# A change to a kernel

A Trainium2 kernel in raw Bass. Each change is traced through the code before it is run; then its result is given, and at the end why.

## The inputs

From the reference program:

~~~python
D_MODEL = 1024
BATCH = 1
SEQ = 1024
DEPTH = 2
GRID_W = 64
CTX_LEN = 256
HEAD_DIM = 64
ROPE_THETA = 10000.0
NORM_EPS = 1e-6
Q_BLOCK = 128
A_HEADS = 4
A_KV_HEADS = 2
B_HEADS = 4
B_QK_DIM = 32
B_V_DIM = 2 * B_QK_DIM
C_HEADS = 8
C_HEAD = 64
C_WIDTH = C_HEADS * C_HEAD
C_DECAY_LORA = 64
C_ICL_LORA = 64
C_GATE_LORA = 128
N_DIR = 2
C_GN_EPS = 64e-5
A_Q = A_HEADS * HEAD_DIM
A_KV = A_KV_HEADS * HEAD_DIM
B_Q = B_HEADS * 2 * B_QK_DIM
B_V = B_HEADS * B_V_DIM
C_SLICE = 3 * C_WIDTH + N_DIR * C_DECAY_LORA + N_DIR * C_ICL_LORA + C_GATE_LORA
IN_SPLITS = (A_Q, A_Q + A_KV, A_Q + 2 * A_KV, A_Q + 2 * A_KV + B_Q, A_Q + 2 * A_KV + 2 * B_Q, A_Q + 2 * A_KV + 2 * B_Q + B_V)
IN_WIDTH = A_Q + 2 * A_KV + 2 * B_Q + B_V + C_SLICE
MIX_WIDTH = A_HEADS * HEAD_DIM + B_HEADS * B_V_DIM + C_WIDTH
N_GROUPS = 4
EXPERTS_PER_GROUP = 8
N_EXPERTS = N_GROUPS * EXPERTS_PER_GROUP
TOP_K = 2
EXPERT_FF = 512
EXPERT_BLOCK = 128
~~~

The reference program's inputs, by name, type and shape:

~~~text
x: float32 [1, 1024, 1024]
c: float32 [1, 1024]
ctx: float32 [1, 256, 1024]
c_ctx: float32 [1024]
w_mod: float32 [2, 1024, 6144]
b_mod: float32 [2, 6144]
g_mix: float32 [2, 1024]
g_ffn: float32 [2, 1024]
w_in: float32 [2, 1024, 3200]
a_q_gain: float32 [2, 64]
a_k_gain: float32 [2, 64]
b_lq1: float32 [2, 32]
b_lk1: float32 [2, 32]
b_lq2: float32 [2, 32]
b_lk2: float32 [2, 32]
b_subln: float32 [2, 64]
c_mu: float32 [2, 1920]
c_w0: float32 [2, 2, 512]
c_w2: float32 [2, 2, 64, 512]
c_a0: float32 [2, 2, 512]
c_a2: float32 [2, 2, 64, 512]
c_g2: float32 [2, 128, 512]
c_k_k: float32 [2, 512]
c_k_a: float32 [2, 512]
c_r_k: float32 [2, 8, 64]
c_ln_w: float32 [2, 512]
c_ln_b: float32 [2, 512]
w_out: float32 [2, 1024, 1024]
r_w_group: float32 [2, 1024, 4]
r_b_group: float32 [2, 4]
r_w_expert: float32 [2, 1024, 32]
r_b_expert: float32 [2, 32]
e_w1: float32 [2, 32, 1024, 512]
e_w3: float32 [2, 32, 1024, 512]
e_w2: float32 [2, 32, 512, 1024]
g_final: float32 [1024]
~~~

## The kernel

This version passes the check below. Parts that the changes do not touch are left out, as marked.

~~~python
from contextlib import ExitStack, contextmanager
import numpy as np
import concourse.bass as bass
from concourse import mybir
F32 = mybir.dt.float32
I32 = mybir.dt.int32
U32 = mybir.dt.uint32
ALU = mybir.AluOpType
ACT = mybir.ActivationFunctionType
AX = mybir.AxisListType
ds = bass.ds
P = 128
D = 1024
DT = D // P
DEPTH = 2
# ... lines 16 to 18 left out
NT = TOK // P
CT = CTX // P
# ... lines 21 to 26 left out
CW = 512
# ... lines 28 to 50 left out
C = 64
# ... lines 52 to 63 left out
def phase(nc, carried=()):
    sems = list(carried)
    with ExitStack() as ctx:
        def sb(name, shape, dt=F32):
            return ctx.enter_context(nc.sbuf_tensor(nc_name(name), shape, dt))
        def sem(name):
            s = nc.alloc_semaphore(nc_name(name))
            sems.append(s)
            return s
# ... lines 73 to 93 left out
    cb, sb = table(32)
# ... lines 95 to 98 left out
    before = [i[:, None] < i[None, :], i[:, None] > i[None, :]]
# ... lines 100 to 120 left out
class Net:
    def __init__(self, nc, ins, out):
        self.ins = ins
        self.out = out
        self.table = {}
        self.x = nc.dram_tensor("s_x", [TOK, D], F32).ap()
        self.mod = nc.dram_tensor("s_mod", [DEPTH, 2, 6 * D], F32).ap()
        self.hT = nc.dram_tensor("s_hT", [NT, P, D], F32).ap()
        self.qkT = nc.dram_tensor("s_qkT", [A_Q + A_KV + 2 * B_Q, TOK], F32).ap()
        self.v = nc.dram_tensor("s_v", [TOK, A_KV + B_V], F32).ap()
        self.y = nc.dram_tensor("s_y", [TOK, D], F32).ap()
        self.scan = nc.dram_tensor("s_scan", [TOK, 9 * CW], F32).ap()
        self.gb = nc.dram_tensor("s_gb", [TOK, 2 * CW], F32).ap()
# ... lines 134 to 200 stand in the diff
QK_W = A_Q + A_KV + 2 * B_Q
QB = QK_W // P
V_W = A_KV + B_V
CHUNK = 480
C_CHUNKS = [(n, CHUNK) for n in range(0, CS, CHUNK)]
A_CHUNKS = [(n, min(CHUNK, ATT - n)) for n in range(0, ATT, CHUNK)]
def heads_of(ap, n=CH):
    return ap.rearrange("p (h d) -> p h d", d=HD)
def input_projection_phase(nc, net, ps, layer):
    ins = net.ins
    LAST = 2 * NT
    SHIFTED = ((0, 112), (112, P - 1))
    with phase(nc) as (sb, sem):
# ... lines 214 to 216 left out
        G, S = sb("G", [P, D]), sb("S", [P, D])
        if FUSE:
            GA, ya, yb = sb("GA", [P, D]), sb("ya", [P, D]), sb("yb", [P, D])
        ga_in, y_in, x_sum, x_st = (sem(n) for n in ("ga_in", "y_in", "x_sum", "x_st"))
        x, h = sb("x", [P, D]), sb("h", [P, D])
# ... lines 222 to 246 left out
        w_in = [sem(f"w_in{c}") for c in range(len(C_CHUNKS))]
# ... lines 248 to 254 left out
        w_ps, a_ps, g_ps, w_added, a_added, g_done, sig_done, l_done = (
            sem(n) for n in ("w_ps", "a_ps", "g_ps", "w_added", "a_added", "g_done", "sig_done", "l_done"))
        ss_done, kroot_done, kka_done, rr_done, kd_done, kd_sum_done, rks_done, bonus_done = (
            sem(n) for n in ("ss_done", "kroot_done", "kka_done", "rr_done", "kd_done", "kd_sum_done", "rks_done",
                             "bonus_done"))
        rv_st, outs_st, gb_st = [sem(f"rv_st{b}") for b in range(2)], sem("outs_st"), sem("gb_st")
        rope_in, v_st = [sem(f"rope_in{b}") for b in range(2)], [sem(f"v_st{b}") for b in range(3)]
        qmean_done, qroot_done, qa_done, b_step, qb_done, qk_ps, qk_done = (
            sem(n) for n in ("qmean_done", "qroot_done", "qa_done", "b_step", "qb_done", "qk_ps", "qk_done"))
        qk_st = [sem(f"qk_st{b}") for b in range(2)]
        no_r = sem("no_r")
        bc = lambda name: ins[name][layer].partition_broadcast(P)
# ... lines 267 to 272 stand in the diff
            return C_CHUNKS if i < NT else A_CHUNKS
        def runs(i, c):
            c0, n = chunks(i)[c]
            if layer < DEPTH - 1 or i % NT >= CT:
                return [(c0, c0 + n)]
            wanted = [(CW, CS)] if i < NT else [(A_Q, A_Q + 2 * A_KV), (A_Q + 2 * A_KV + B_Q, ATT)]
            return [(max(a, c0), min(b, c0 + n)) for a, b in wanted if a < c0 + n and b > c0]
        def chunks_through(i, c):
            return (sum(bool(runs(t, k)) for t in range(i) for k in range(len(chunks(t))))
                    + sum(bool(runs(i, k)) for k in range(c + 1)))
        def chunks_before(i):
# ... lines 284 to 286 left out
        with nc.Block() as block:
            @block.sync
            def _(sp):
# ... lines 290 to 296 left out
                def load_mod(j):
                    m = net.mod[layer][j]
                    if FUSE:
                        at = net.mod[layer - 1][j][5 * D:6 * D]
                        sp.dma_start(GA[:], at.partition_broadcast(P)).then_inc(ga_in, 16)
                    sp.dma_start(G[:], m[D:2 * D].partition_broadcast(P)).then_inc(g_in[j], 16)
                    sp.dma_start(S[:], m[0:D].partition_broadcast(P)).then_inc(g_in[j], 16)
                def load_w(src, c, at, n):
                    cols = ins["w_in"][layer].rearrange("(t p) n -> p t n", p=P)[:, :, at + src:at + src + n]
                    sp.dma_start(w[:, c, :, 0:n], cols).then_inc(w_in[c], 16)
# ... lines 307 to 312 left out
                consts = [(mu, bc("c_mu")), (w2, ins["c_w2"][layer].rearrange("z r c -> (z r) c")),
                          (a2, ins["c_a2"][layer].rearrange("z r c -> (z r) c")), (g2, ins["c_g2"][layer]),
                          (w0, bc("c_w0")), (a0, bc("c_a0")), (kk_g, bc("c_k_k")), (ka_g, bc("c_k_a")),
                          (rk_g, ins["c_r_k"][layer].rearrange("h d -> (h d)").partition_broadcast(P))]
# ... lines 317 to 374 left out
                for i in range(-1, LAST + 2):
# ... lines 376 to 403 left out
                    if i == -1:
                        for buf, src in consts:
                            sp.dma_start(buf[:], src).then_inc(c_in, 16)
                        for at, n, name in ((0, 4, "a_q_gain"), (4, 2, "a_k_gain")):
                            rep = bc(name).unsqueeze(1).broadcast_to([P, n, HD])
                            sp.dma_start(gains[:, at:at + n, :], rep).then_inc(gains_in, 16)
# ... lines 410 to 419 left out
            def _(pool):
                def gather(t):
                    if t > 0:
                        pool.wait_ge(x_sum, t)
                    for j, y in enumerate((ya, yb)):
                        pool.indirect_dma_start(y[:], None, net.ye,
                                                bass.IndirectOffsetOnAxis(net.row[:, t, j:j + 1], 0)
                                                ).then_inc(y_in, 16)
                if FUSE:
                    gather(0)
                pool.memset(minus_half[:], -0.5).then_inc(half_set, 1)
                if layer == DEPTH - 1:
                    for b in range(CT):
# ... lines 433 to 438 stand in the diff
                        last = j in (CT - 1, NT - 1)
                        pool.wait_ge(po_done, chunks_before(j + 1 if last else j + 2))
                        pool.wait_ge(prev_in[j % 2], 48 * (j // 2 + 1))
                        for a, b in SHIFTED:
                            pool.dma_start(pf[j % 2][a:b, :], po[j % 3][a + 1:b + 1, :], accum_op=ALU.add
                                           ).then_inc(next_in, 16)
                        after = ins["k_zero"] if last else po[(j + 1) % 3][0:1, :]
                        pool.dma_start(pf[j % 2][P - 1:P, :], after, accum_op=ALU.add).then_inc(next_in, 16)
                    if FUSE and i + 2 < NT:
                        gather(i + 2)
                    if i + 1 < NT:
# ... lines 450 to 472 left out
                    if a is not None:
# ... lines 474 to 477 left out
                        if a >= CT:
                            RB = slice(A_Q + A_KV, QK_W)
# ... lines 480 to 482 left out
                            n0 = (a - CT) * 3
                            pool.wait_ge(rope_in[a % 2], 16 * ((a - CT) // 2 + 1))
                            if a > CT:
                                pool.wait_ge(qb_done, a - CT)
                            for n in range(2):
                                pool.tensor_tensor(t4[:, :, n, :], x4[:, :, 1 - n, :], s4[:, :, n, :], ALU.mult
                                                   ).then_inc(b_step, 1)
                            pool.wait_ge(b_step, n0 + 2)
                            pool.tensor_tensor(qk[:, B], qk[:, B], rope[:, 0, RB], ALU.mult).then_inc(b_step, 1)
                            pool.wait_ge(b_step, n0 + 3)
# ... lines 493 to 498 stand in the diff
                    if c >= len(chunks(i)) or not 0 <= i < LAST:
                        return
                    c0 = chunks(i)[c][0]
                    if c == 0 and i >= 3:
                        if i - 3 < NT:
                            act.wait_ge(pf_done, i - 2)
                            if i - 2 < NT:
                                act.wait_ge(prev_in[i % 2], 48 * ((i - 2) // 2 + 1))
                        else:
                            act.wait_ge(v_st[i % 3], 32 * len([k for k in range(NT, i - 2) if k % 3 == i % 3]))
# ... lines 509 to 515 left out
                def step(i):
# ... lines 517 to 543 left out
                    if is_tile(j):
                        act.wait_ge(w_added, j + 1)
                        act.wait_ge(a_added, j + 1)
                        act.activation(pre[:], pre[:], ACT.Sigmoid).then_inc(sig_done, 1)
                        if j > 0:
                            act.wait_ge(outs_st, 64 * j)
                        act.wait_ge(sig_done, j + 1)
# ... lines 551 to 558 left out
                    if a is not None:
# ... lines 560 to 571 left out
            def _(dve):
# ... lines 573 to 581 left out
                    dve.drain()
                    dve.scalar_tensor_tensor(ya[:], yb[:], gate[1], ya[:], ALU.mult, ALU.add)
                    dve.drain()
                    if t in (0, CT):
                        dve.wait_ge(ga_in, 16 if t < CT else 32)
                    dve.tensor_tensor(ya[:], ya[:], GA[:], ALU.mult)
                    dve.drain()
                    dve.wait_ge(x_in, 16 * (t + 1))
                    dve.tensor_tensor(x[:], x[:], ya[:], ALU.add).then_inc(x_sum, 1)
                if FUSE:
                    add_experts(0)
# ... lines 593 to 598 stand in the diff
                    dve.tensor_scalar(small[:, 1:2], small[:, 0:1], 1.0 / D, EPS, ALU.mult, ALU.add
                                      ).then_inc(mean_done, 1)
                def norm_row(i):
                    t = i + 1
                    dve.wait_ge(root_done, t + 1)
                    dve.scalar_tensor_tensor(h[:], x[:], small[:, 3:4], G[:], ALU.mult, ALU.mult
                                             ).then_inc(x_used, 1)
                    dve.drain()
                    dve.tensor_tensor(h[:], h[:], S[:], ALU.add).then_inc(h_done, 1)
                def mix(j, part, done):
                    f, cur = pf[j % 2][:, part], po[j % 3][:, part]
# ... lines 610 to 624 left out
                def gates(j):
# ... lines 626 to 628 left out
                    dve.tensor_tensor(pre[:, 0:2, :], ps[:, 6:8, :], w0[:], ALU.add).then_inc(w_added, 1)
                    dve.wait_ge(a_ps, j + 1)
                    dve.tensor_tensor(pre[:, 2:4, :], ps[:, 4:6, :], a0[:], ALU.add).then_inc(a_added, 1)
                def directions(j):
# ... lines 633 to 638 left out
                    dve.wait_ge(sig_done, j + 1)
# ... lines 640 to 683 left out
                        dve.drain()
                        dve.tensor_tensor(qk[:, A], qk[:, A], rope[:, 0, A], ALU.mult)
                        dve.drain()
                        last = dve.tensor_tensor(qk[:, A], qk[:, A], turned[:, A], ALU.add)
                    last.then_inc(qa_done, 1)
                for i in range(-1, LAST + 1):
                    if i + 1 < NT:
                        scale_row(i)
                    if is_tile(i - 3):
                        directions(i - 3)
                    if i == CT - 1:
# ... lines 695 to 700 stand in the diff
                        mix(i - 2, LOW, low_done)
                        mix(i - 2, MAIN, pf_done)
                        key_norm(i - 2)
                    if is_tile(i - 3):
                        bonus(i - 3)
                    if is_tile(i - 2):
                        gates(i - 2)
                    if FUSE and i + 2 < NT:
                        add_experts(i + 2)
                    a = attn_tile(i)
                    if a is not None:
# ... lines 712 to 714 left out
            def _(pe):
                pe.wait_ge(ident_in, 16)
                def project(i, c):
# ... lines 718 to 726 left out
                    if i in (0, CT, NT):
                        pe.wait_ge(w_in[c], 32 if i == NT else 16)
# ... lines 729 to 735 left out
                def turn_rows(t):
# ... lines 737 to 741 left out
                    for b in range(2):
                        for n in range(4):
                            at = (4 * b + n) * P
                            tr = pe.transpose(ps[:, 4 + b, n * P:(n + 1) * P], h[:, at:at + P], ident[:])
                        tr.then_inc(hT_ps, 1)
                def turn_low(j):
                    pe.wait_ge(low_done, j + 1)
                    if j > 0:
                        pe.wait_ge(g_done, j)
                    for n in range(3):
                        at = 3 * CW + n * P
                        tr = pe.transpose(ps[:, 6, n * P:(n + 1) * P], pf[j % 2][:, at:at + P], ident[:])
                    tr.then_inc(lt_ps, 1)
                def lora(j, i):
                    if j == 0:
                        pe.wait_ge(c_in, 16 * 9)
# ... lines 758 to 763 stand in the diff
                    mm.then_inc(w_ps, 1)
                    if i + 1 < NT:
                        pe.wait_ge(hT_done, 2 * (i + 2))
                    if j > 0:
                        pe.wait_ge(a_added, j)
                    for z in range(NZ):
                        q = slice(64 * z, 64 * z + 64)
                        mm = pe.matmul(ps[:, 4 + z, :], lt[q, 1, :], a2[q, :], start=True, stop=True)
                    mm.then_inc(a_ps, 1)
                def gate(j):
                    pe.wait_ge(w_added, j + 1)
                    pe.matmul(ps[:, 6, :], lt[:, 2, :], g2[:], start=True, stop=True).then_inc(g_ps, 1)
                def turn_queries(a):
                    pe.wait_ge(qa_done, a + 1)
                    if a >= CT:
                        pe.wait_ge(qb_done, a - CT + 1)
                    if a > 0:
                        pe.wait_ge(qk_done, 2 * a)
                    pe.wait_ge(a_added, NT)
                    qk = po[(NT + a) % 3]
                    at = [0, 128, 512, 640, 256, 768, 896]
                    for n, c0 in enumerate(at):
# ... lines 786 to 793 stand in the diff
                    if is_tile(i - 2):
                        turn_low(i - 2)
                    project(i, 2)
                    if is_tile(i - 2):
                        lora(i - 2, i)
                    project(i, 3)
                    if is_tile(i - 2):
                        gate(i - 2)
                    a = attn_tile(i)
                    if a is not None:
                        turn_queries(a)
HEADS = 8
GROUPS = 4
# ... lines 807 to 810 left out
def attention_phase(nc, net, ps, layer):
    ins = net.ins
# ... lines 813 to 816 left out
    with phase(nc) as (sb, sem):
# ... lines 818 to 848 left out
        y_mean, y_root, y_done, stored = sem("y_mean"), sem("y_root"), sem("y_done"), sem("stored")
        SCORE = [ps[:, 3 * s:3 * s + 3, :].rearrange("p b n -> p (b n)") for s in range(2)]
        def tiles(eng, n, tile):
# ... lines 852 to 854 left out
            with eng.Fori(0, (n - 2) // 2) as q:
# ... lines 856 to 886 left out
        def load_queries(eng, pt, i, par):
            k = pt.tiles(i)
            if not isinstance(k, int) or k >= 2:
                eng.wait_ge(scores, (k - 1) * MAPS)
# ... lines 891 to 893 left out
            for r in range(2):
                eng.dma_start(qs[par][HD * r:HD * r + HD, 0:GROUPS, :], qa).then_inc(q_in[par], 16)
            for r in range(3):
                eng.dma_start(qs[par][32 * r:32 * r + 32, GROUPS:, :], qb).then_inc(q_in[par], 16)
        with nc.Block() as block:
            @block.sync
            def _(sp):
# ... lines 901 to 909 left out
                sp.sem_inc(stored, 16)
                for n, pt in enumerate(PARTS):
                    def store(i):
                        sp.wait_ge(y_done, pt.tiles(i) + 1)
                        sp.dma_start(rows(net.y, i * P + pt.r0)[:, 0:512], yo[:]).then_inc(stored, 16)
                    def tile(i, par, first, last, nth):
# ... lines 916 to 927 left out
                        if not first:
                            store(i - 1)
                        if last:
                            store(i)
                    tiles(sp, pt.n, tile)
                sp.wait_ge(stored, (n_tiles + 1) * 16)
            @block.gpsimd
            def _(pool):
                for j, src in enumerate(("b_lq1", "b_lq2", "b_lk1", "b_lk2")):
                    pool.dma_start(lam_in[:, j, :], ins[src][layer].partition_broadcast(P)).then_inc(c_in, 16)
                gain = ins["b_subln"][layer].partition_broadcast(P).unsqueeze(1).broadcast_to([P, 4, HD])
# ... lines 939 to 955 left out
            def _(act):
# ... lines 957 to 960 left out
                for pt in PARTS:
                    def exp(i, par, n):
# ... lines 963 to 966 left out
                        act.activation(dst[:, 0:pt.keys], SCORE[n % 2][:, 0:pt.keys], ACT.Exp, bias=nm[:, m:m + 1],
# ... lines 968 to 973 left out
                    def tile(i, par, first, last, nth):
                        for g in range(GROUPS + last):
                            if not first or g > 0:
                                for c in range(1, pt.nc):
                                    at = pt.a_place(first and g == 1, g - 1) + c if g > 0 else pt.nc + c
                                    take(i, g - 1, 0, c, pt.bank(par, first, g - 1, at))
# ... lines 980 to 990 left out
            def _(dve):
# ... lines 992 to 999 left out
                for pt in PARTS:
# ... lines 1001 to 1020 left out
                    def finish(i, par, bank):
# ... lines 1022 to 1028 left out
                        dve.wait_ge(stored, (k + 1) * 16)
# ... lines 1030 to 1067 left out
            def _(pe):
                pe.wait_ge(ident_in, 16)
                for pt in PARTS:
                    def fill(i, par, n, nth):
# ... lines 1072 to 1080 left out
                        for c, k0 in enumerate(range(0, pt.keys, 512)):
                            w = min(512, pt.keys - k0)
                            if r == 0:
                                at, q, kb = slice(64 * (c % 2), 64 * (c % 2) + 64), g, g // 2
                            else:
                                at, q = slice(32 * c, 32 * c + 32), GROUPS + 2 * g + (r - 1)
                                kb = 2 + 2 * g + (r - 1)
                            mm = pe.matmul(SCORE[n % 2][:, k0:k0 + w], qs[par][at, q, :], KT[at, kb, k0:k0 + w],
                                           start=True, stop=True)
                        mm.then_inc(scores, 1)
                    def turn_chunk(i, g, kind, c, bank):
# ... lines 1092 to 1096 left out
                        src = p_b0[g % 2] if kind else p_a
                        for t in range(n):
                            tr = pe.transpose(ps[:, bank, t * P:(t + 1) * P],
                                              src[:, (t0 + t) * P:(t0 + t + 1) * P], ident[:])
                        tr.then_inc(chunk_ps, 1)
                    def weigh(i, g, bank):
                        pe.wait_ge(pT_done, pt.turn(i, g, 1, pt.nc - 1) + 1)
                        for t in range(pt.kt):
                            for kind in range(2):
                                v0 = A_KV + HD * (g % GROUPS) if kind else HD * (g % GROUPS // 2)
                                src = pT_b if kind else pT_a[g % 2]
                                mm = pe.matmul(ps[HD * kind:HD * kind + HD, bank, 0:P], V[:, t, v0:v0 + HD],
                                               src[:, t * P:(t + 1) * P], start=(t == 0), stop=(t == pt.kt - 1),
# ... lines 1110 to 1177 left out
class ScanInputs:
    PAIR = 2
    HALF = (slice(0, C), slice(C, P))
    def __init__(self, nc, net, layer):
        self.nc, self.net, self.layer, self.sems, self.room = nc, net, layer, [], ExitStack()
        def sb(name, shape):
            return self.room.enter_context(nc.sbuf_tensor(nc_name(name), shape, F32))
        def sem(name):
            self.sems.append(nc.alloc_semaphore(nc_name(name)))
            return self.sems[-1]
# ... lines 1188 to 1199 left out
        ins, half = self.net.ins, self.HALF
# ... lines 1201 to 1207 left out
    def load_chunk(self, sp, i, j, lat):
        half = self.HALF
        for z in range(NZ):
            src = self.net.scan[ds(self.row_of(i, j, z, lat), C), :]
            for dst, c0 in ((self.lw[half[z], j, :], SCAN_L + z * CW),
# ... lines 1213 to 1215 left out
                sp.dma_start(dst, src[:, c0:c0 + CW]).then_inc(self.in_sem[j], 16)
    def load_v(self, sp, i, par, lat):
        for j in range(self.PAIR):
            for z in range(NZ):
                src = self.net.scan[ds(self.row_of(i, j, z, lat), C), :]
                sp.dma_start(self.vu[par][self.HALF[1 - z], j, z].rearrange("p h c -> p (h c)"),
                             src[:, SCAN_V:SCAN_V + CW]).then_inc(self.v_in[par], 16)
# ... lines 1223 to 1228 left out
def reserve_scan(nc, net, ps, layer):
    net.ahead = ExitStack()
    net.w_out = net.ahead.enter_context(nc.sbuf_tensor(nc_name("w_out"), [P, DT, D], F32))
    net.w_route = net.ahead.enter_context(nc.sbuf_tensor(nc_name("w_route"), [P, DT, NG + NE], F32))
    net.first = ScanInputs(nc, net, layer)
def scan_phase(nc, net, ps, layer):
    ins = net.ins
    PAIR = 2
# ... lines 1237 to 1240 left out
    with phase(nc, net.first.sems) as (sb, sem):
# ... lines 1242 to 1263 left out
        stored = [sem("stored%d" % j) for j in range(PAIR)]
# ... lines 1265 to 1272 left out
        half = (slice(0, C), slice(C, P))
# ... lines 1274 to 1286 left out
        with nc.Block() as block:
            @block.sync
            def _(sp):
# ... lines 1290 to 1299 left out
                def store(i, lat):
                    if i < SILENT:
                        return
                    for j in range(PAIR):
                        sp.wait_ge(out_done, outs_before(i) * 2 + (j + 1))
                        for z in range(NZ):
                            sp.dma_start(net.yd[z][ds(row_of(i, j, z, lat), C), :], yo[half[z], j, :]
                                         ).then_inc(stored[j], 16)
# ... lines 1308 to 1313 left out
                for i in range(1, PAIRS - 1):
                    load(i + 1, i + 1 >= NL)
                    store(i - 1, i - 1 >= NL)
                    load_v(i + 1, (i + 1) % 2, i + 1 >= NL)
                store(PAIRS - 2, True)
                store(PAIRS - 1, True)
                sp.wait_ge(ahead_in, 48)
                for j in range(PAIR):
                    sp.wait_ge(stored[j], 32 * outs_before(PAIRS))
            @block.gpsimd
            def _(pool):
# ... lines 1325 to 1327 left out
                def load_tables():
                    for name in ("ident", "before", "before_e", "token", "e_col"):
                        pool.dma_start(net.table[name][:], ins["k_" + name]).then_inc(k_in, 16)
                    for name in ("rev", "e_row", "m_row", "iota"):
                        pool.dma_start(net.table[name][:], ins["k_" + name].partition_broadcast(P)).then_inc(k_in, 16)
                    pool.dma_start(net.table["j_row"][:], ins["k_j_row"].partition_broadcast(1)).then_inc(k_in, 16)
                    for l in range(DEPTH):
                        br = net.table["br"][:, l]
                        pool.dma_start(br[:, 0:NG], ins["r_b_group"][l].partition_broadcast(P)).then_inc(k_in, 16)
                        pool.dma_start(br[:, NG:], ins["r_b_expert"][l].partition_broadcast(P)).then_inc(k_in, 16)
                        pool.dma_start(net.table["pos_row"][:, l], ins["k_pos"][l].partition_broadcast(NE)
                                       ).then_inc(k_in, 16)
                        pool.dma_start(net.table["room_row"][:, l], ins["k_room"][l].partition_broadcast(NE)
# ... lines 1341 to 1355 left out
                free = [(b, c) for b in range(min(BLOCKS), NB) for c in range(D // CW)] if layer == 0 else []
# ... lines 1357 to 1371 left out
            def _(act):
                act.wait_ge(c_in, 128)
                def step(i, ahead, behind, par):
# ... lines 1375 to 1407 left out
                    def take_out(j):
# ... lines 1409 to 1411 left out
                        if outs_before(i - 1) > 0:
                            act.wait_ge(stored[j], outs_before(i - 1) * 32)
# ... lines 1414 to 1540 left out
            def _(pe):
                pe.wait_ge(c_in, 128)
                pe.wait_ge(ones_set, 2)
                def step(i, ahead, behind, par):
# ... lines 1545 to 1564 left out
                    def turn(j):
                        for kind, src in enumerate((rat, kbt[par])):
# ... lines 1567 to 1571 left out
                            for h in range(CH):
                                tr = pe.transpose(ps[:, 2 * kind + h // 4, (h % 4) * P:(h % 4 + 1) * P],
                                                  src[:, j, h].rearrange("p z d -> p (z d)"), ident[:])
# ... lines 1575 to 1706 left out
def mix_output_phase(nc, net, ps, layer):
    ins = net.ins
# ... lines 1709 to 1712 left out
    NW, QC = 512, 4
    GROUP_AT = [2, 5, 8] if layer < DEPTH - 1 else []
    strip = lambda c: slice(32 * c, 32 * c + 2)
    with phase(nc) as (sb, sem):
# ... lines 1717 to 1719 left out
        gain = sb("gain", [P, D])
        GA, G, S = sb("GA", [P, 2, D]), sb("G", [P, 2, D]), sb("S", [P, 2, D])
        y = [sb(f"y{b}", [P, D]) for b in range(2)]
        y1, y2 = [sb(f"y1{b}", [P, CW]) for b in range(2)], [sb(f"y2{b}", [P, CW]) for b in range(2)]
        gb = [sb(f"gb{b}", [P, 2, CW]) for b in range(2)]
        x, f = [sb(f"x{b}", [P, D]) for b in range(2)], [sb(f"f{b}", [P, D]) for b in range(2)]
        ysq, xg, fs = sb("ysq", [P, CW]), sb("xg", [P, D]), sb("fs", [P, D])
        yT, fT = sb("yT", [P, DT, P]), sb("fT", [P, DT, P])
        st, small = sb("st", [P, 5, CH]), sb("small", [P, 4])
        if GROUP_AT:
            w_mod = sb("w_mod", [P, DT, QC * NW])
            bias, res = sb("bias", [P, len(GROUP_AT), NW]), sb("res", [P, len(GROUP_AT), NW])
        bias_clear, bias_in, w_mod_in, mod_ps, mod_added, mod_stored = (
            sem(s) for s in ("bias_clear", "bias_in", "w_mod_in", "mod_ps", "mod_added", "mod_stored"))
# ... lines 1734 to 1746 left out
        with nc.Block() as block:
            @block.sync
            def _(sp):
# ... lines 1750 to 1761 left out
                def load_x(t):
                    b = t % 2
                    seg, at = ("ctx", T0 + t) if cond(t) else ("lat", T0 + t - CT)
# ... lines 1765 to 1767 left out
                    sp.dma_start(x[b][:], stream_rows(net, layer, seg, at)).then_inc(x_in[b], 16)
# ... lines 1769 to 1777 left out
            def _(pool):
                bc = lambda ap: ap.partition_broadcast(P)
                pool.dma_start(lnw[:], bc(ins["c_ln_w"][layer])).then_inc(ln_in, 16)
                pool.dma_start(lnb[:], bc(ins["c_ln_b"][layer])).then_inc(ln_in, 16)
                for j in reversed(range(conds)):
                    pool.dma_start(GA[:, j, :], bc(net.mod[layer][j][2 * D:3 * D])).then_inc(mod_in, 16)
                pool.dma_start(gain[:], bc(ins["g_ffn"][layer])).then_inc(mod_in, 16)
                for j in reversed(range(conds)):
                    pool.dma_start(G[:, j, :], bc(net.mod[layer][j][4 * D:5 * D])).then_inc(mod_in, 16)
                    pool.dma_start(S[:, j, :], bc(net.mod[layer][j][3 * D:4 * D])).then_inc(mod_in, 16)
                def load_group(g):
                    cols = slice(g * QC * NW, (g + 1) * QC * NW)
                    src = ins["w_mod"][layer + 1].rearrange("(p t) n -> p t n", t=DT)[:, :, cols]
                    pool.dma_start(w_mod[:], src).then_inc(w_mod_in, 16)
                def store_group(g):
                    for c in range(QC):
                        at = (g * QC + c) * NW
                        pool.dma_start(net.mod[layer + 1][:, at:at + NW], res[strip(c), g, :]).then_inc(mod_stored, 16)
                if GROUP_AT:
                    load_group(0)
                    pool.memset(bias[:], 0.0).then_inc(bias_clear, 1)
                    pool.wait_ge(bias_clear, 1)
                    for g in range(len(GROUP_AT)):
                        for c in range(QC):
                            at = (g * QC + c) * NW
                            src = ins["b_mod"][layer + 1][at:at + NW].partition_broadcast(2)
                            pool.dma_start(bias[strip(c), g, :], src).then_inc(bias_in, 16)
# ... lines 1805 to 1807 left out
                for g in range(len(GROUP_AT)):
                    pool.wait_ge(mod_added, g + 1)
                    store_group(g)
                if GROUP_AT:
                    pool.wait_ge(mod_stored, 16 * QC * len(GROUP_AT))
# ... lines 1813 to 1854 left out
            def _(dve):
# ... lines 1856 to 1875 left out
                def var_x(t):
                    dve.wait_ge(x_sq, t + 1)
                    dve.tensor_scalar(small[:, 1:2], small[:, 0:1], 1.0 / D, EPS, ALU.mult, ALU.add
# ... lines 1879 to 1896 left out
                def norm_y(t):
# ... lines 1898 to 1914 left out
                    dve.tensor_tensor(y[b][:, CW:D], v, gb[b][:, 0, :], ALU.mult)
# ... lines 1916 to 1921 left out
                def add_bias(g):
                    if g == 0:
                        dve.wait_ge(bias_in, 16 * QC * len(GROUP_AT))
                    dve.wait_ge(mod_ps, g + 1)
                    dve.tensor_tensor(res[:, g, :], ps[:, FB + 1, :], bias[:, g, :], ALU.add).then_inc(mod_added, 1)
# ... lines 1927 to 1951 left out
            def _(pe):
# ... lines 1953 to 1969 left out
                def turn_f(t):
# ... lines 1971 to 1973 left out
                    if t in GROUP_AT:
                        pe.wait_ge(mod_added, GROUP_AT.index(t) + 1)
# ... lines 1976 to 1984 left out
                def modulate(g):
                    pe.wait_ge(w_mod_in, 16 * (g + 1))
                    for q in range(DT):
                        for c in range(QC):
                            mm = pe.matmul(ps[strip(c), FB + 1, :], net.act[:, q, :], w_mod[:, q, c * NW:(c + 1) * NW],
                                           start=(q == 0), stop=(q == DT - 1))
                    mm.then_inc(mod_ps, 1)
                pe.wait_ge(ident_in, 16)
                turn_y(0)
                for t in range(n + 1):
# ... lines 1995 to 2002 left out
                    if t in GROUP_AT:
                        modulate(GROUP_AT.index(t))
    net.ahead.close()
def expert_plan(layer):
    left = list(enumerate(ROOM[layer]))
    blocks, ranks, first_unit = [], [], {}
    for group in ORDER[layer]:
        at, spans = 4 * len(blocks), []
        for c in group:
            r = next(i for i, u in left if u == int(c, 16))
            left.remove((r, int(c, 16)))
            spans.append((len(ranks), at, at + int(c, 16)))
            first_unit[r] = at
            ranks.append(r)
            at += int(c, 16)
        for b in range(4 * len(blocks), at, 4):
# ... lines 2019 to 2029 left out
def expert_phase(nc, net, ps, layer):
    ins = net.ins
# ... lines 2032 to 2041 left out
    T = slice(t0, NT)
    with phase(nc) as (sb, sem):
        ident, before, before_e, rev, e_row, m_row, j_row, iota, token, e_col = (
            net.table[s] for s in ("ident", "before", "before_e", "rev", "e_row", "m_row", "j_row", "iota", "token",
                                   "e_col"))
# ... lines 2047 to 2067 left out
        w2 = [sb(f"w2{b}", [P, HF, D]) for b in range(3)]
        xg = [sb(f"xg{b}", [P, D]) for b in range(NX)]
# ... lines 2070 to 2072 left out
        yo = [sb(f"yo{b}", [P, D]) for b in range(2)]
# ... lines 2074 to 2076 left out
        if LAST:
            GA, gain = sb("GA", [P, D]), sb("gain", [P, D])
# ... lines 2079 to 2089 left out
        summed, sq_done, var_done, root_done, o_done, out_stored = (
            sem(s) for s in ("summed", "sq_done", "var_done", "root_done", "o_done", "out_stored"))
# ... lines 2092 to 2104 left out
        stored = [sem(f"stored{b}") for b in range(2)]
# ... lines 2106 to 2112 left out
        def overflow(eng, block):
            used = eng.value_load(net.blocks[0:1, OVER:OVER + 1], min_val=0, max_val=OVER)
            with eng.Fori(0, OVER // TRIO) as g:
                with eng.If(g * TRIO < used):
                    for j in range(TRIO):
                        block(g * TRIO + j)
        with nc.Block() as block:
            @block.sync
            def _(sp):
# ... lines 2122 to 2126 left out
                def load(w, name, e, done):
                    src = ins[name][layer].rearrange("e (p t) f -> e p (t f)", p=P)[ds(e, 1)]
                    sp.dma_start(w[:].rearrange("p t f -> p (t f)"), src.rearrange("o p n -> (o p) n")
# ... lines 2130 to 2156 left out
                if LAST:
                    for w, free, r0 in ((w1, w1_free, CTX), (w3, w3_free, CTX + 4 * P)):
                        sp.wait_ge(free, NE + 1)
                        sp.dma_start(w[2][:].rearrange("p t f -> p (t f)").rearrange("p (a d) -> p a d", d=D),
# ... lines 2161 to 2200 left out
            def _(act):
                if LAST:
                    act.dma_start(GA[:], net.mod[layer][0][5 * D:6 * D].partition_broadcast(P)).then_inc(c_in, 16)
                    act.dma_start(gain[:], ins["g_final"].partition_broadcast(P)).then_inc(c_in, 16)
# ... lines 2205 to 2217 left out
                def store(k, row0, b, free, experts, done):
                    act.wait_ge(down, k + 1)
                    if experts:
                        act.sem_inc(free, experts)
                    if not LAST:
                        act.activation(yo[b][:], ps[:, DN:DN + 2, :], ACT.Copy).then_inc(y_done, 1)
                    act.wait_ge(y_done, k + 1)
                    act.dma_start(rows(net.ye, row0), yo[b][:]).then_inc(done, 16)
                for k in range(K + 1):
# ... lines 2227 to 2230 left out
                    if k > 0:
                        if k > 2 and not LAST:
                            act.wait_ge(stored[(k - 1) % 2], 16 * ((k - 1) // 2))
                        store(k - 1, (k - 1) * P, (k - 1) % 2, w2_free, done_in(k - 1), stored[(k - 1) % 2])
                act.sem_inc(act_step, 1)
                def extra(i):
                    if not LAST:
                        act.wait_ge(stored[0], 16 * ((K + 1) // 2))
                    sigmoid(i + K, 0)
                    turn_h(i + K)
                    store(i + K, (i + K) * P, 0, ov_free, 1, ov_st)
# ... lines 2242 to 2244 left out
                for b in range(2):
                    act.wait_ge(stored[b], 16 * ((K + 1 - b) // 2))
                if LAST:
# ... lines 2248 to 2251 left out
                    for t in range(n):
                        s = stat[t % 2]
                        act.wait_ge(summed, t + 1)
# ... lines 2255 to 2262 left out
            def _(dve):
# ... lines 2264 to 2310 left out
                small = slice(0, NE)
# ... lines 2312 to 2458 left out
                def put_row(k):
                    if k > 1:
                        dve.wait_ge(stored[k % 2], 16 * (k // 2))
# ... lines 2462 to 2471 left out
                def extra(i):
# ... lines 2473 to 2479 left out
                    if LAST:
                        dve.wait_ge(stored[0], 16 * ((K + 1) // 2))
# ... lines 2482 to 2484 left out
                def add_rows(t):
# ... lines 2486 to 2490 left out
                    dve.tensor_tensor(ya[t], ya[t], xf[t], ALU.add).then_inc(summed, 1)
# ... lines 2492 to 2497 left out
                for t in range(n + 1 if LAST else 0):
# ... lines 2499 to 2502 left out
                    if t < n:
                        s = stat[t % 2]
                        dve.wait_ge(sq_done, t + 1)
                        dve.tensor_scalar(s[:, 1:2], s[:, 0:1], 1.0 / D, EPS, ALU.mult, ALU.add).then_inc(var_done, 1)
            @block.tensor
            def _(pe):
# ... lines 2509 to 2533 left out
                def turn_x(x):
                    for t in range(DT):
                        tr = pe.transpose(ps[:, XB + t // 4, (t % 4) * P:(t % 4 + 1) * P], x[:, t:D:DT], ident[:])
# ... lines 2537 to 2548 left out
                def arrived(w_in, k):
                    for p, _, _, first, _ in blocks[k]:
                        if first:
                            pe.wait_ge(w_in[p % 3], 16 * (p // 3 + 1))
                def put_out(k):
# ... lines 2554 to 2557 left out
                    for c in range(2):
                        mm = product(DN + c, hT, w2, strips(blocks[k]), HF, slice(c * 512, (c + 1) * 512))
# ... lines 2560 to 2562 left out
                for k in range(K):
# ... lines 2564 to 2567 left out
                    mm = product(UP, xT, w1, strips(blocks[k]), DT, slice(0, FF))
# ... lines 2569 to 2573 left out
                    product(UP + 1, xT, w3, strips(blocks[k]), DT, slice(0, FF)).then_inc(up, 1)
# ... lines 2575 to 2582 left out
                def extra(i):
# ... lines 2584 to 2587 left out
                    product(UP, xT, w1, whole, DT, slice(0, FF))
                    product(UP + 1, xT, w3, whole, DT, slice(0, FF)).then_inc(up, 1)
# ... lines 2590 to 2592 left out
                    for c in range(2):
                        mm = product(DN + c, hT, w2, whole, HF, slice(c * 512, (c + 1) * 512))
                    mm.then_inc(down, 1)
                overflow(pe, extra)
INPUTS = ["x", "c", "ctx", "c_ctx", "w_mod", "b_mod", "g_mix", "g_ffn", "w_in", "a_q_gain", "a_k_gain",
# ... lines 2598 to 2621 left out
def build(nc, ins, out):
    net = Net(nc, ins, out)
    with (nc.psum_tensor("ps", [P, 8, 512], F32) as ps_t, nc.sbuf_tensor("logits", [P, NT, NG + NE], F32) as logits,
          nc.sbuf_tensor("gate", [P, NT, 2], F32) as gate, nc.sbuf_tensor("row", [P, NT, 2], U32) as row,
          nc.sbuf_tensor("blocks", [1, OVER + 1 + NE], I32) as blocks, nc.sbuf_tensor("act", [P, DT, 2], F32) as act):
        ps = ps_t[:]
        net.act = act
        net.logits, net.gate, net.row, net.blocks = logits, gate, row, blocks
# ... lines 2630 to 2635 left out
    for layer in range(DEPTH):
# ... lines 2637 to 2640 left out
def kernel(**inputs):
# ... lines 2642 to 2644 left out
    arrays, ins = {}, {}
    for name, a in {**{n: inputs[n] for n in INPUTS}, **constants()}.items():
        a = np.ascontiguousarray(a)
        arrays[f"in_{name}"] = a
        ins[name] = nc.dram_tensor(f"in_{name}", a.shape, mybir.dt.from_np(a.dtype), kind="ExternalInput").ap()
    out = nc.dram_tensor("out_0", (1, SEQ, D), F32, kind="ExternalOutput").ap()
    build(nc, ins, out)
    return run_bass_kernel_spmd(nc, [arrays], core_ids=[0]).results[0]["out_0"]
~~~

## The check

Each version is built for the chip and then run in the instruction-level simulator with its race detector on. The run must end, and the outputs must be finite and agree with the reference within bounds. A version can fail by a data race, a semaphore race, a deadlock, NaN or inf, wrong values, a read of memory that it has not written, or a refusal by the build. The simulator fills memory that was never written with NaN and refuses most reads of bytes that still belong to an earlier tile. The race detector takes semaphore waits and drains, with what follows from them, as order. Queue order serves between TensorE's matmuls and transposes, except in the row-tile case below; on another engine it does not order a compute instruction's write after an earlier compute instruction's read, whatever the distance. It also counts as data races, when nothing orders them, two engines on one PSUM bank and 32-partition quadrant, reads included; two matmuls from different row tiles of one tiling mode into one bank and quadrant; and two Pool instructions in which different Q7 cores both read or both write the same 16 partitions, the cores being counted from each operand's start partition. A wait on an engine's compute instruction covers its earlier compute instructions. Most reads of SBUF or PSUM bytes last written under another tensor's name are refused, padding included.

## Change 1, to the kernel above

~~~diff
--- before.py
+++ after.py
@@ -134,67 +134,65 @@
         self.yd = nc.dram_tensor("s_yd", [NZ, TOK, CW], F32).ap()
         self.f = nc.dram_tensor("s_f", [TOK, D], F32).ap()
         self.ye = nc.dram_tensor("s_ye", [NB * P, D], F32).ap()
+MOD_N, MOD_C = 512, 4
+THIRD = MOD_N * MOD_C
+def strip(c):
+    return slice(32 * c, 32 * c + 2)
 def modulation_phase(nc, net, ps):
-    NW = 512
-    NCH = 6 * D // NW
-    QC = 4
-    NBK = NCH // QC
-    WB = 4
     ins = net.ins
     with phase(nc) as (sb, sem):
         cond = sb("cond", [P, 2, DT])
         sig = sb("sig", [P, 2, DT])
         act = net.act
-        wt = [sb(f"wt{b}", [P, 6 * D]) for b in range(WB)]
-        bias = sb("bias", [P, NBK, NW])
-        res = sb("res", [P, NBK, NW])
-        cond_in, sig_done, act_done, b_in = sem("cond_in"), sem("sig_done"), sem("act_done"), sem("b_in")
-        w_in = [sem(f"w_in{b}") for b in range(WB)]
-        w_used, added, stored = (sem(n) for n in ("w_used", "added", "stored"))
-        chunk = lambda t, c: t[32 * (c % QC):32 * (c % QC) + 2, c // QC, :]
-        def store(eng, first):
-            for c in range(first, NCH, 2):
-                eng.wait_ge(added, c + 1)
-                eng.dma_start(net.mod[0][:, c * NW:(c + 1) * NW], chunk(res, c)).then_inc(stored, 16)
+        wt = [sb(f"wt{n}", [P, THIRD]) for n in range(DT)]
+        bias = sb("bias", [P, MOD_N])
+        res = sb("res", [P, MOD_N])
+        cond_in, sig_done, act_done, b_clear, b_in = (
+            sem(n) for n in ("cond_in", "sig_done", "act_done", "b_clear", "b_in"))
+        w_in = [sem(f"w_in{n}") for n in range(DT)]
+        summed, added, stored = (sem(n) for n in ("summed", "added", "stored"))
         with nc.Block() as block:
             @block.sync
             def _(sp):
                 sp.dma_start(cond[:, 0, :], ins["c"].rearrange("o (p t) -> p (o t)", t=DT)).then_inc(cond_in, 16)
                 sp.dma_start(cond[:, 1, :], ins["c_ctx"].rearrange("(p t) -> p t", t=DT)).then_inc(cond_in, 16)
                 for n in range(DT):
-                    if n >= WB:
-                        sp.wait_ge(w_used, n - WB + 1)
-                    src = ins["w_mod"][0].rearrange("(p t) n -> p t n", t=DT)[:, n, :]
-                    sp.dma_start(wt[n % WB][:], src).then_inc(w_in[n % WB], 16)
-                store(sp, 0)
+                    src = ins["w_mod"][0].rearrange("(p t) n -> p t n", t=DT)[:, n, 0:THIRD]
+                    sp.dma_start(wt[n][:], src).then_inc(w_in[n], 16)
+                sp.wait_ge(added, 1)
+                for c in range(0, MOD_C, 2):
+                    sp.dma_start(net.mod[0][:, c * MOD_N:(c + 1) * MOD_N], res[strip(c), :]).then_inc(stored, 16)
+                sp.wait_ge(stored, MOD_C * 16)
             @block.scalar
             def _(act_e):
                 act_e.wait_ge(cond_in, 32)
                 act_e.activation(sig[:], cond[:], ACT.Sigmoid).then_inc(sig_done, 1)
-                for c in range(NCH):
-                    src = ins["b_mod"][0][c * NW:(c + 1) * NW].partition_broadcast(2)
-                    act_e.dma_start(chunk(bias, c), src).then_inc(b_in, 16)
-                store(act_e, 1)
-                act_e.wait_ge(stored, NCH * 16)
+                act_e.wait_ge(b_clear, 1)
+                for c in range(MOD_C):
+                    src = ins["b_mod"][0][c * MOD_N:(c + 1) * MOD_N].partition_broadcast(2)
+                    act_e.dma_start(bias[strip(c), :], src).then_inc(b_in, 16)
+                act_e.wait_ge(added, 1)
+                for c in range(1, MOD_C, 2):
+                    act_e.dma_start(net.mod[0][:, c * MOD_N:(c + 1) * MOD_N], res[strip(c), :]).then_inc(stored, 16)
             @block.vector
             def _(dve):
+                dve.memset(bias[:], 0.0).then_inc(b_clear, 1)
+                dve.memset(ps[:, 0, :], 0.0).then_inc(b_clear, 1)
                 dve.wait_ge(sig_done, 1)
                 dve.tensor_tensor(act[:].rearrange("p t j -> p j t"), cond[:], sig[:], ALU.mult).then_inc(act_done, 1)
-                dve.wait_ge(b_in, NCH * 16)
-                dve.wait_ge(w_used, DT)
-                for c in range(NCH):
-                    q = slice(32 * (c % QC), 32 * (c % QC) + 2)
-                    dve.tensor_tensor(chunk(res, c), ps[q, c // QC, :], chunk(bias, c), ALU.add).then_inc(added, 1)
+                dve.wait_ge(b_in, MOD_C * 16)
+                dve.wait_ge(summed, 1)
+                dve.tensor_tensor(res[:], ps[:, 0, :], bias[:], ALU.add).then_inc(added, 1)
             @block.tensor
             def _(pe):
                 pe.wait_ge(act_done, 1)
+                pe.wait_ge(b_clear, 2)
                 for n in range(DT):
-                    pe.wait_ge(w_in[n % WB], (n // WB + 1) * 16)
-                    for c in range(NCH):
-                        q = slice(32 * (c % QC), 32 * (c % QC) + 2)
-                        mm = pe.matmul(ps[q, c // QC, :], act[:, n, :], wt[n % WB][:, c * NW:(c + 1) * NW],
+                    pe.wait_ge(w_in[n], 16)
+                    for c in range(MOD_C):
+                        mm = pe.matmul(ps[strip(c), 0, :], act[:, n, :], wt[n][:, c * MOD_N:(c + 1) * MOD_N],
                                        start=(n == 0), stop=(n == DT - 1))
-                    mm.then_inc(w_used, 1)
+                mm.then_inc(summed, 1)
 FIRST = {"ctx": 0, "lat": CT}
 SCAN_R, SCAN_V, SCAN_A, SCAN_B, SCAN_K, SCAN_L = 0, CW, 2 * CW, 3 * CW, 5 * CW, 7 * CW
 DECAY = float(np.exp(np.float32(-0.5)))
@@ -267,6 +265,12 @@
         R, K, V = (lambda j, c=c: pf[j % 2][:, c * CW:(c + 1) * CW] for c in range(3))
         LOW, MAIN = slice(3 * CW, CS), slice(0, 3 * CW)
         A, B = slice(0, A_Q + A_KV), slice(A_Q + A_KV + V_W - B_V, QK_W + V_W - B_V)
+        PIECES = (6 * D // THIRD - 1) * DT if layer == 0 else 0
+        if PIECES:
+            w_mod, res = sb("w_mod", [P, THIRD]), sb("res", [P, MOD_N])
+        wm_in, wm_used, res_clear, res_in, mod_added, mod_stored = (
+            sem(n) for n in ("wm_in", "wm_used", "res_clear", "res_in", "mod_added", "mod_stored"))
+        piece_of = lambda i: i - 1 if 0 <= i - 1 < PIECES else None
         is_tile = lambda j: 0 <= j < NT
         segment = lambda t: ("ctx", t) if t < CT else ("lat", t - CT)
         def chunks(i):
@@ -433,6 +437,28 @@
                         pool.memset(po[b][:, 0:CW], 0.0).then_inc(no_r, 1)
                     pool.wait_ge(no_r, CT)
                 pool.wait_ge(half_set, 1)
+                def load_piece(n):
+                    if n > 0:
+                        pool.wait_ge(wm_used, n)
+                    third = 1 + n // DT
+                    src = ins["w_mod"][0].rearrange("(p t) n -> p t n", t=DT)[:, n % DT, third * THIRD:(third + 1) * THIRD]
+                    pool.dma_start(w_mod[:], src).then_inc(wm_in, 16)
+                def load_bias(g):
+                    for c in range(MOD_C):
+                        at = (1 + g) * THIRD + c * MOD_N
+                        pool.dma_start(res[strip(c), :], ins["b_mod"][0][at:at + MOD_N].partition_broadcast(2)
+                                       ).then_inc(res_in, 16)
+                def store_mod(g):
+                    pool.wait_ge(mod_added, DT * (g + 1))
+                    for c in range(MOD_C):
+                        at = (1 + g) * THIRD + c * MOD_N
+                        pool.dma_start(net.mod[0][:, at:at + MOD_N], res[strip(c), :]).then_inc(mod_stored, 16)
+                    pool.wait_ge(mod_stored, 16 * MOD_C * (g + 1))
+                if PIECES:
+                    pool.memset(res[:], 0.0).then_inc(res_clear, 1)
+                    pool.wait_ge(res_clear, 1)
+                    load_bias(0)
+                    load_piece(0)
                 def step(i):
                     j = i - 2
                     if is_tile(j):
@@ -493,6 +519,14 @@
                             pool.tensor_tensor(qk[:, B], qk[:, B], turned[:, RB], ALU.add).then_inc(qb_done, 1)
                 for i in range(-1, LAST + 1):
                     step(i)
+                    n = piece_of(i)
+                    if n is not None:
+                        if n + 1 < PIECES:
+                            load_piece(n + 1)
+                        if n % DT == DT - 1:
+                            store_mod(n // DT)
+                            if n + 1 < PIECES:
+                                load_bias(n // DT + 1)
             @block.scalar
             def _(act):
                 def take_po(i, c):
@@ -593,6 +627,14 @@
                 set_gain(1)
                 if layer == DEPTH - 1:
                     dve.wait_ge(no_r, CT)
+                if PIECES:
+                    dve.memset(ps[:, 7, :], 0.0).then_inc(res_clear, 1)
+                def add_piece(n):
+                    if n % DT == 0:
+                        dve.wait_ge(res_in, 16 * MOD_C * (n // DT + 1))
+                    dve.wait_ge(wm_used, n + 1)
+                    dve.drain()
+                    dve.tensor_tensor(res[:], res[:], ps[:, 7, :], ALU.add).then_inc(mod_added, 1)
                 def scale_row(i):
                     t = i + 1
                     dve.wait_ge(sq_done, t + 1)
@@ -695,6 +737,8 @@
                         set_gain(0)
                     if i + 1 < NT:
                         norm_row(i)
+                    if piece_of(i) is not None:
+                        add_piece(piece_of(i))
                     if i == 2:
                         dve.wait_ge(c_in, 16 * 9)
                     if is_tile(i - 2):
@@ -758,6 +802,8 @@
                     pe.wait_ge(lt_done, 3 * (j + 1))
                     if j > 0:
                         pe.wait_ge(w_added, j)
+                    if piece_of(i) is not None:
+                        pe.wait_ge(mod_added, piece_of(i) + 1)
                     for z in range(NZ):
                         q = slice(64 * z, 64 * z + 64)
                         mm = pe.matmul(ps[:, 6 + z, :], lt[q, 0, :], w2[q, :], start=True, stop=True)
@@ -786,8 +832,23 @@
                         tr = pe.transpose(ps[:, 4 + n // 4, (n % 4) * P:(n % 4 + 1) * P], qk[:, c0:c0 + P], ident[:])
                         if n in (3, QB - 1):
                             tr.then_inc(qk_ps, 1)
+                def modulate(i):
+                    n = piece_of(i)
+                    if n is None:
+                        return
+                    pe.wait_ge(res_clear, 2)
+                    pe.wait_ge(wm_in, 16 * (n + 1))
+                    if i >= 3:
+                        pe.wait_ge(w_added, min(i - 2, NT))
+                    if n > 0:
+                        pe.wait_ge(mod_added, n)
+                    for c in range(MOD_C):
+                        mm = pe.matmul(ps[strip(c), 7, :], net.act[:, n % DT, :], w_mod[:, c * MOD_N:(c + 1) * MOD_N],
+                                       start=True, stop=True)
+                    mm.then_inc(wm_used, 1)
                 for i in range(-1, LAST + 1):
                     project(i, 0)
+                    modulate(i)
                     project(i, 1)
                     if i + 1 < NT:
                         turn_rows(i + 1)
~~~

### Trace

1. Hunks in order.
 - Modulation phase: eight `wt[n]` of [P, 2048], `bias` and `res` of [P, 512], PSUM bank 0, and semaphores `b_clear`, `b_in`, `w_in[n]`, `summed`, `added`, `stored`. Only columns 0:2048 of `net.mod[0]` are written.
 - Projection setup: `w_mod`, `res` (layer 0 only), six semaphores, `piece_of`.
 - Pool setup: `load_piece`, `load_bias`, `store_mod`, a memset of `res`, first loads.
 - Pool loop: next piece, store and next bias.
 - DVE: memset of bank 7, `add_piece`, and its call after `norm_row`.
 - PE: a wait in `lora`, a new `modulate(i)` into bank 7, and its call after `project(i, 0)`.

2. Modulation, `bias`. DVE runs `memset(bias)` and then `memset(ps[:, 0, :])`, both adding 1 to `b_clear`. ACT waits for 1, PE for 2. Can the second memset satisfy ACT's wait early? Both increments come from DVE, whose queue is strict FIFO, so the value 1 is always the bias memset. ACT's four DMAs bring `b_in` to 64, and DVE waits for `MOD_C * 16` = 64, so the add reads bias after both writers.

3. Modulation, bank 0. For n = 0..7, four matmuls write partitions 0:2, 32:34, 64:66 and 96:98. Each strip is its own quadrant, and `start=(n == 0)` clears only the quadrant written, so the four open groups do not disturb each other (the Trainium skill's PSUM page on the zero region). The full-height add reads partitions such as 2..31, which the memset filled; PE waited for `b_clear` 2 and DVE waits for `summed`. Those bytes are written and ordered.

4. Modulation, stores. SP sends c = 0, 2 and ACT sends c = 1, 3, each after `added` 1. SP waits for `stored` 64, the total of all four, so no partial value is relied upon. Tiles `wt` take 8 × 8 KiB in place of 4 × 24 KiB. SP's removed `w_used` waits go with the removed buffer reuse, since each `wt[n]` is loaded once.

5. Is anything beyond column 2048 needed early? Layer 0 `load_mod` reads `m[0:D]` and `m[D:2 * D]`, exactly 0:2048. Columns 2D:5D are read in `mix_output_phase`, after this phase. The GA load refers to `layer - 1` under FUSE. Nothing reads them too soon in the printed lines.

6. Piece counts: `PIECES` = (6144 // 2048 - 1) * 8 = 16, so pieces 0..15 run at i = 1..16. With 1280 rows, NT = 10 and LAST = 20, so all sixteen lie inside the loops. Piece 0 has third 1, row block 0; piece 7 third 1, block 7; piece 15 third 2, block 7. PE uses `net.act[:, n % DT, :]`, the matching block. `start=True` on each is right, as DVE accumulates in `res`.

7. Bank 7 on PE. Its other writer is `lora` with z = 1 (`ps[:, 6 + z, :]`), read by DVE through `ps[:, 6:8, :]`.
 - i = 1, 2: no lora has run yet; at i = 2 `modulate` comes before lora(0).
 - i = 3: waits `w_added` 1, the gates read of tile 0.
 - i = 11: waits 9, tile 8. i = 12: waits 10, tile 9. Later i: still 10.
 In the other direction, lora(0) at i = 2 waits `mod_added` 2, and lora(9) at i = 11 waits 11: the add of the piece just produced. Successive pieces wait `mod_added` n. The printed turn_low, gate, turn_rows and turn_queries use banks 4, 5, 6. Bank 7 holds.

8. `w_mod` reuse: `load_piece(n + 1)` waits `wm_used` n + 1, counted on the last of four matmuls, which complete in order. Only one load is in flight on `wm_in`, and PE waits 16(n + 1).

9. `res` on DVE: `add_piece(n)` has a drain before each add, so the read of the previous sum is ordered. At n = 8 it waits `res_in` 128. Pool reaches `load_bias(1)` after `store_mod(0)` has waited `mod_added` 8 and `mod_stored` 64, so neither old sum nor store overlaps the new bias.

10. Deadlock? At iteration i Pool, after `step(i)`, waits `wm_used` i, produced by PE `modulate(i)`. That needs project(i, 0), `wm_in` 16i, whose load Pool issues in its setup or iteration i - 1, and `w_added` of at most i - 2 and `mod_added` i - 1, these two from DVE iteration i - 1 or earlier. DVE's add at i needs only that matmul; at i = 1 and i = 9 it also needs the bias, which Pool issues in its setup and at the end of iteration 8. lora at i needs an add that DVE issues before `mix(i - 2)`. No cycle appears; parts of `project` and the ACT step are left out.

11. Space: `w_mod` and `res` add 8 KiB + 2 KiB, only in layer 0. The total cannot be formed from the printed lines; the FUSE buffers of the other layer take 12 KiB, which suggests room. The bias DMAs write [2, 512] slices from a broadcast, a legal source.

12. Initial clear of `res`. Pool:
 `pool.memset(res[:], 0.0).then_inc(res_clear, 1)`
 `pool.wait_ge(res_clear, 1)`
 then `load_bias(0)`, whose DMAs write `res[strip(c), :]`. DVE:
 `dve.memset(ps[:, 7, :], 0.0).then_inc(res_clear, 1)`.
 Is the value 1 surely Pool's? Unlike step 2, the two increments come from two engines. Before its memset DVE has `set_gain(1)`, and Pool has the wait on `half_set`. No printed line makes DVE's memset wait for Pool's. If DVE finishes first, `res_clear` is 1 while Pool's memset may still be in flight, and Pool goes on to issue the bias DMAs. The memset and the bias DMAs then write the same bytes of `res` unordered.

13. Does anything close that? For the detector Pool issue order does not: the DMA is issued from Pool's queue but writes through the SDMA engines, so only completion orders it after the memset. `set_gain`'s body is left out, yet it would have to wait on a Pool event after the memset, and no Pool event is incremented there except `res_clear` itself and the later bias and piece loads. PE's `wait_ge(res_clear, 2)` needs both increments and is sound; only the wait for 1 is ambiguous.

14. Weighing: banks, piece indices, stores and progress check out. The one fault is the shared `res_clear`: a wait for 1 that either the Pool or the DVE increment can meet. It sits at the start of the layer 0 projection phase. The data race between memset and bias DMAs is its consequence on one schedule, while the ambiguous wait exists on every schedule, so the semaphore race should be reported first.

Verdict before the run: it fails with a semaphore race (chance of passing: 6 in 100).

### Result

The version failed with a semaphore race.

~~~text
SemaphoreRace: DVE (I-1292) increments semaphore 173:res_clear_1 from 1 to 2 and is not ordered after Pool (I-536)'s wait for it >= 1, which can be met by Pool (I-534) (incremented it to 1) and also by this update: on hardware the wait may pass after either.
~~~

## Trying a fix

Step 12 found it: DVE (I-1292) is the bank 7 memset, Pool (I-534) the clear of res, Pool (I-536) its wait for res_clear_1 >= 1. The bank clear needs its own semaphore; making Pool wait for both would add a dependence on left-out DVE setup.

~~~diff
--- before.py
+++ after.py
@@ -269,6 +269,6 @@
         if PIECES:
             w_mod, res = sb("w_mod", [P, THIRD]), sb("res", [P, MOD_N])
-        wm_in, wm_used, res_clear, res_in, mod_added, mod_stored = (
-            sem(n) for n in ("wm_in", "wm_used", "res_clear", "res_in", "mod_added", "mod_stored"))
+        wm_in, wm_used, res_clear, bank_clear, res_in, mod_added, mod_stored = (
+            sem(n) for n in ("wm_in", "wm_used", "res_clear", "bank_clear", "res_in", "mod_added", "mod_stored"))
         piece_of = lambda i: i - 1 if 0 <= i - 1 < PIECES else None
         is_tile = lambda j: 0 <= j < NT
@@ -629,5 +629,5 @@
                     dve.wait_ge(no_r, CT)
                 if PIECES:
-                    dve.memset(ps[:, 7, :], 0.0).then_inc(res_clear, 1)
+                    dve.memset(ps[:, 7, :], 0.0).then_inc(bank_clear, 1)
                 def add_piece(n):
                     if n % DT == 0:
@@ -837,5 +837,5 @@
                     if n is None:
                         return
-                    pe.wait_ge(res_clear, 2)
+                    pe.wait_ge(bank_clear, 1)
                     pe.wait_ge(wm_in, 16 * (n + 1))
                     if i >= 3:
~~~

Each clear now has one producer and one count: Pool waits for its own memset, PE for the DVE memset. DVE still reaches the cleared res through res_in, whose DMAs follow Pool's wait. No new wait can close a cycle. The patch takes one more semaphore. The remaining risk is a second fault in bank 7 or in left-out lines of project and the ACT step. Chance of passing: 86 in 100.

The patched version passed the check.

The pass confirms the split: Pool's wait for 1 can be met only by Pool's clear of `res`, and PE's wait only by DVE's clear of bank 7. It cures the fault in the simulator (the patched version was not run on a chip). Nothing of the change is given up and no order is added between Pool and DVE; the price is one semaphore. The printed lines show no second place to mend.

## Why change 1 failed

The rule is the checker's, stated in the message: a wait that another increment can also meet, one not ordered after it, is a race. DVE's increment was ordered neither after Pool's wait nor after the increment that it counted. Before the change these lines needed no such order: the projection phase had neither clear, and the modulation phase produced all of `net.mod[0]`.

Whether a chip would be harmed was not run. If DVE came first, Pool could pass its wait with its memset not known complete, and for the detector nothing else orders the DMAs of `load_bias(0)` after the memset. The Trainium skill's GPSIMD Engine Reference has completion gate only what waits on the instruction's semaphore, and here that wait could pass without it. How likely the timing is depends on `set_gain`, whose body is left out.

The trace in hindsight. The forecast was right. Step 12 decided it: it set the two `res_clear` increments against Pool's wait for 1 and saw that they come from different engines, where step 2's `b_clear` pair comes from DVE alone. Step 13 kept PE's wait for 2 apart as sound, and the message names only Pool's wait. Steps 7, 10, 11 and 13 rested partly on left-out lines: other users of bank 7, parts of `project` and the ACT step, the space total, and `set_gain`. For layer 0 the message bears out step 13, since it finds DVE's increment unordered after Pool's wait. The pass of the patched version, with only the semaphore split, settles bank 7, space and progress for the simulator.

To carry over. When a change lets two engines increment one new semaphore, check every wait below the full total: if either engine's increment can meet it and the other is ordered neither after the wait nor after the increments that the wait counts, it does not show that the intended producer has finished.
